# A change to a kernel

A Trainium2 kernel in Tile for eight cores. Each change is traced through the code before it is run; then its result is given, and at the end why.

## The inputs

From the reference program:

~~~python
D_MODEL = 1024
BATCH = 1
SEQ = 512
DEPTH = 2
GRID_W = 64
CTX_LEN = 256
D_MIX = D_MODEL
HEAD_DIM = 64
D_ATT = D_MIX // 4
D_RWKV = D_MIX // 4
D_POOL = D_MIX // 4
D_FOUR = D_MIX - D_ATT - D_RWKV - D_POOL
N_Q_HEADS = D_ATT // HEAD_DIM
N_KV_HEADS = 2
D_KV = N_KV_HEADS * HEAD_DIM
N_RWKV_HEADS = D_RWKV // HEAD_DIM
POOL_WINDOWS = (2, 4, 8, 16)
N_POOL_GROUPS = 4
POOL_GROUP = D_POOL // N_POOL_GROUPS
N_FOUR_GROUPS = 4
FOUR_GROUP = D_FOUR // N_FOUR_GROUPS
DECAY_RANK = 32
ICL_RANK = 32
GATE_RANK = 64
D_FF = 2816
Q_BLOCK = 128
ROPE_THETA = 10000.0
LN_EPS = 1e-5
QK_EPS = 1e-6
GN_EPS = 64e-5
N_SUB = 3
DEEPNORM_ALPHA = (2 * DEPTH) ** 0.25
DEEPNORM_BETA = (8 * DEPTH) ** -0.25
SPLIT_SIZES = (D_ATT, D_KV, D_KV, D_RWKV, D_RWKV, D_RWKV, D_RWKV, D_POOL, D_FOUR)
D_IN = D_ATT + 2 * D_KV + 4 * D_RWKV + D_POOL + D_FOUR
kernel_name = "hybrid_headgroup_dit_block"
F32 = jnp.float32
~~~

The reference program's inputs, by name, type and shape, before any split over the cores:

~~~text
x: bfloat16 [1, 512, 1024]
c: bfloat16 [1, 1024]
ctx: bfloat16 [1, 256, 1024]
c_ctx: bfloat16 [1024]
w_mod: bfloat16 [2, 1024, 9216]
b_mod: bfloat16 [2, 9216]
ln_g: bfloat16 [2, 3, 1024]
ln_b: bfloat16 [2, 3, 1024]
w_ffn_in: bfloat16 [2, 2, 1024, 5632]
w_ffn_out: bfloat16 [2, 2, 2816, 1024]
w_in: bfloat16 [2, 1024, 2048]
q_norm_g: bfloat16 [2, 64]
k_norm_g: bfloat16 [2, 64]
rwkv_mu: bfloat16 [2, 6, 256]
decay_w0: bfloat16 [2, 2, 256]
decay_w1: bfloat16 [2, 2, 256, 32]
decay_w2: bfloat16 [2, 2, 32, 256]
icl_a0: bfloat16 [2, 2, 256]
icl_a1: bfloat16 [2, 2, 256, 32]
icl_a2: bfloat16 [2, 2, 32, 256]
gate_g1: bfloat16 [2, 256, 64]
gate_g2: bfloat16 [2, 64, 256]
k_k: bfloat16 [2, 256]
k_a: bfloat16 [2, 256]
r_k: bfloat16 [2, 4, 64]
gn_g: bfloat16 [2, 256]
gn_b: bfloat16 [2, 256]
pool_w: bfloat16 [2, 4, 64, 64]
pool_scale: bfloat16 [2, 256]
fourier_w: bfloat16 [2, 256, 256]
w_out: bfloat16 [2, 1024, 1024]
~~~

## The kernel

This version passes the check below. Parts that the changes do not touch are left out, as marked.

~~~python
import math
import numpy as np
import concourse.bass as bass
from concourse import mybir
F32, F16, BF, I32 = mybir.dt.float32, mybir.dt.float16, mybir.dt.bfloat16, mybir.dt.int32
A, O, AX_X = mybir.ActivationFunctionType, mybir.AluOpType, mybir.AxisListType.X
G8 = [list(range(8))]
ALL, HEAD = ("core_a", "core_b", "hbm"), ("core_a", "core_b")
ALPHA = 4.0 ** 0.25
CDEC = -math.exp(-0.5)
YS = 1.0 / 64
PSB = {"F": 2, "D": 2, "Q": 2, "A": 2}
# ... lines 13 to 59 left out
        st, ic = (strict, incl) if d == 0 else (strict.T, incl.T)
# ... lines 61 to 77 left out
def kernel(tc, ins, outs):
    nc = tc.nc
    V, S, T, GP, SP = nc.vector, nc.scalar, nc.tensor, nc.gpsimd, nc.sync
# ... lines 81 to 93 left out
    from contextlib import ExitStack
    es = ExitStack()
    with es:
# ... lines 97 to 102 left out
        def ps(shape, dt=F32, tag="Q"):
            n = 1
            for q in shape[1:]:
                n *= q
            full = pp.tile([128, 512 if dt == F32 else 1024], dt, tag="ps" + tag, name="ps" + tag, bufs=PSB[tag])
            v = full[0:shape[0], 0:n]
            if len(shape) == 3:
                v = v.rearrange("p (a b) -> p a b", a=shape[1])
            elif len(shape) == 4:
                v = v.rearrange("p (a b c) -> p a b c", a=shape[1], b=shape[2])
            return v
# ... lines 114 to 133 left out
        class Arena:
# ... lines 135 to 139 left out
            def t(self, shape, dt, name, at=None):
# ... lines 141 to 150 left out
                nm = f"{name}_{uid[0]}"
# ... lines 152 to 291 left out
        def run(g):
            for _ in g:
                pass
# ... lines 295 to 314 left out
        def rsqrt(y, v, tmp):
# ... lines 316 to 318 left out
            for _ in range(2):
# ... lines 320 to 339 left out
        def post2(r, p, l, j, st, nxt):
# ... lines 341 to 350 left out
            if nxt is not None:
                gg, bb, _ = mods[nxt[0]]
# ... lines 353 to 366 left out
        def ffn_run(jobs, hooks={}, tail=(), fin=None, fill=(), pre={}):
            AA.reset()
            fb = [{"sl": [AA.t([128, 256], F32, "silu") for _ in range(2)], "act": AA.t([128, 3, 256], F16, "act"),
                   "snd": AA.t([128, 8, 8, 32], F16, "snd"), "rcv": AA.t([128, 8, 8, 32], F16, "rcv")} for _ in range(2)]
            def gu(i, m):
                l, j, st, _ = jobs[i]
# ... lines 373 to 382 left out
            def dn(i):
                l, j, st, _ = jobs[i]
                wd, bu, ga = wdn[l, j], fb[i % 2], mods[l][2]
                for k in range(8):
                    if k % 2 == 0:
                        py = ps([128, 2, 8, 32], tag="D")
# ... lines 389 to 397 left out
            def psum_(i):
                l, j, st, _ = jobs[i]
# ... lines 400 to 408 left out
            with tc.manual_schedule(engines=MAN):
                n = len(jobs)
                fills = list(fill)
                def step():
                    for f in list(fills):
                        if next(f, 1) == 1:
                            fills.remove(f)
                for i in range(n):
# ... lines 417 to 426 left out
                    next(d_)
                    if i:
                        p = stats(rs)
                    run(d_)
# ... lines 431 to 435 left out
                for g in fills:
                    run(g)
# ... lines 438 to 536 left out
        def mixer(l, last, nxt):
# ... lines 538 to 550 left out
            KD = {}
            for kind, nc_, tg in (("c", 2, "D"), ("l", 4, "F")):
# ... lines 553 to 559 left out
            kc, kl = KD["c"], KD["l"]
            pj = {}
            tb = {"tanh": None, "pre": None}
            def setup():
                V.memset(kc.zB[H0, :, 0:1], 0.0)
                V.memset(kc.zB[H1, :, 129:130], 0.0)
                V.memset(kl.zB[H0, :, 0:1], 0.0)
                V.memset(kl.zB[H1, :, 257:258], 0.0)
                for o in (kc, kl):
                    V.memset(o.p2p[:, 0:1], 0.0)
                    V.memset(o.p2p[:, 2 * o.N + 1:2 * o.N + 2], 0.0)
            def proj(st):
                hh = hT[st]
                o = kc if st == "c" else kl
# ... lines 574 to 606 left out
                if st == "b":
                    V.tensor_copy(kl.zB[H1, :, 0:1], kl.zB[H0, :, 256:257])
                    V.tensor_copy(kl.zB[H0, :, 257:258], kl.zB[H1, :, 1:2])
# ... lines 610 to 627 left out
            def projt(st):
                hh = hT[st]
                i0 = {"a": 0, "b": 2, "c": 4}[st]
                qk, vpf = at["qk"], at["vpf"]
                for i in (i0, i0 + 1):
                    p = ps([128, 320], tag="A")
                    for k in range(8):
                        T.matmul(p, hh[:, k, 128 * (i % 2):128 * (i % 2) + 128], W_[:, k, 0:320], start=k == 0, stop=k == 7)
                    V.tensor_copy(qk[:, i, :], p[:, 0:128])
                    S.copy(vpf[:, i, :], p[:, 128:320])
                    yield
            def qkprep(st):
                i0 = {"a": 0, "b": 2, "c": 4}[st]
                r = slice(2 * i0, 2 * i0 + 4)
                qk = at["qk"][:].rearrange("p i (q c) -> p (i q) c", q=2)[:, r]
                t1, t2, ss = at["qt1"][:, r], at["qt2"][:, r], at["ss"]
                GP.tensor_tensor(t2, qk, qk, O.mult)
                yield
                V.tensor_reduce(ss[:, 0, r], t2, AX_X, O.add)
                yield
                GP.tensor_tensor(t1, qk, d["gc"][:].rearrange("p i q c -> p (i q) c")[:, r], O.mult)
                sw = lambda a, e: a.rearrange("p a (i e) -> p a i e", e=2)[:, :, :, e]
                gs12 = d["gs"][:].rearrange("p i q c -> p (i q) c")[:, r]
                for e in range(2):
                    GP.tensor_tensor(sw(t2, e), sw(qk, 1 - e), sw(gs12, e), O.mult)
                GP.tensor_tensor(t1, t1, t2, O.add)
                ex(S.activation(ss[:, 1, r], ss[:, 0, r], A.Ln, scale=1.0 / 64, bias=eps_t[:, 1:2]))
                ex(S.activation(ss[:, 1, r], ss[:, 1, r], A.Exp, scale=-0.5))
                yield
                V.tensor_tensor(at["qk16"][:, r], t1, bc(ss[:, 1, r], 2, 64), O.mult)
                yield
                p = ps([128, 256], F16, tag="A")
                for i in range(2):
                    g_(T.transpose(p[0:64, 128 * i:128 * i + 128], at["qk16"][:, 2 * (i0 + i) + 1, :], eye[:]))
                yield
                S.copy(at["kT"][:, 128 * i0:128 * i0 + 256], p[0:64, :])
                yield
# ... lines 665 to 720 left out
            def gatebonus(o):
                kn, N = o.kind, o.N
                sendC = at["sendC"]
                if kn == "c" and last:
                    V.memset(sendC[0:64, :, :, 64:96], 0.0)
                    return
                r_, v_ = o.rkv[:, 0, :], o.rkv[:, 2, :]
                sg_ = RA.t([128, 2 * N], F16, "sg" + kn, RA.pos["s2" + kn])
                V.tensor_scalar(sg_[64:128, :], o.th[64:128, :], 0.5, 0.5, O.mult, O.add)
                p = ps([128, 2 * N], tag="Q")
                g_(T.matmul(p[0:64], d["w2"][64:128, :], sg_[64:128, :], start=True, stop=True))
                yield
                if kn == "l":
                    S.mul(sgt(sendC[0:64, :, 1, 0:64]), gst(p[0:64]), 0.5)
                else:
                    S.mul(sendC[0:64, :, 1, 64:96], st8(p[0:64]), 0.5)
                yield
                pr = RA.t([128, N], F16, "prod" + kn)
                V.tensor_tensor(pr[:], r_, o.kd[:], O.mult)
                p = ps([128, N], tag="Q")
                for hf in range(2):
                    g_(T.matmul(p[hrow(hf), :], d["rkb"][hrow(hf), :], pr[hrow(hf), :], start=True, stop=True))
                yield
                for hf in range(2):
                    if kn == "l":
                        V.tensor_tensor(sendC[0:64, :, 0, 32 * hf:32 * hf + 32], st8(p[hrow(hf), :]), st8(v_[hrow(hf), :]), O.mult)
                    else:
                        V.tensor_tensor(sendC[0:64, 4 * hf:4 * hf + 4, 0, 64:96], st4(p[hrow(hf), :]), st4(v_[hrow(hf), :]), O.mult)
                yield
            def gram(o):
# ... lines 751 to 787 left out
                o.TB = [[RA.t([128, 2, 2, 64], F16, f"TB{q}" + kn) for q in range(nq)] for _ in range(2)]
# ... lines 789 to 811 left out
            def gram2(o):
                n, tg, kn, cn = o.n, o.tg, o.kind, o.cn
                gt = "Q" if kn == "l" else "D"
# ... lines 815 to 858 left out
            def merges(o):
                n, tg, kn = o.n, o.tg, o.kind
                nq = n // 2
                o.TTf = RA.t([64, 2, n, 64], F16, "TTf" + kn)
                Yb = [RA.t([128, 2, 64], F16, f"Y{q}" + kn) for q in range(nq)]
                for lv in range(1, 6):
                    pys = []
                    for q in range(nq):
                        tb = o.TB[(lv - 1) % 2][q]
                        py = ps([128, 2, 64], tag=tg)
                        for c in range(2):
                            for hf in range(2):
                                rows = hrow(hf)
                                T.matmul(py[rows, c, :], o.LM[lv][rows, 2 * q + c, :], tb[rows, 0, c, :], start=True, stop=True)
                        pys.append(py)
                    yield
                    for q in range(nq):
                        S.copy(Yb[q][:], pys[q])
                    yield
                    pts = []
                    for q in range(nq):
                        tb, Y = o.TB[(lv - 1) % 2][q], Yb[q]
                        pt = ps([128, 2, 2, 64], tag=tg)
                        for w in ((1,) if lv == 5 else (0, 1)):
                            for c in range(2):
                                for hf in range(2):
                                    rows = hrow(hf)
                                    if w:
                                        T.matmul(pt[rows, 1, c, :], Y[rows, c, :], tb[rows, 1, c, :], start=True, stop=True)
                                    else:
                                        T.matmul(pt[rows, 0, c, :], tb[rows, 1, c, :], Y[rows, c, :], start=True, stop=True)
                        pts.append(pt)
                    yield
                    for q in range(nq):
                        tb, pt = o.TB[(lv - 1) % 2][q], pts[q]
                        if lv < 5:
                            V.tensor_tensor(o.TB[lv % 2][q][:], pt, tb[:], O.add)
                        else:
                            for hf in range(2):
                                V.tensor_tensor(o.TTf[:, hf, 2 * q:2 * q + 2, :], pt[hrow(hf), 1], tb[hrow(hf), 1], O.add)
                    yield
# ... lines 900 to 905 left out
            def trans(o):
                n, tg, kn = o.n, o.tg, o.kind
                TTff = o.TTf[:].rearrange("p h c k -> p (h c) k")
                m = 2 * n
                UVa, UVb = o.UVa, o.UVb
                W1a, W1b = RA.t([64, m, 64], F16, "W1a" + kn, RA.pos["AR" + kn]), RA.t([64, m, 64], F16, "W1b" + kn, RA.pos["AR" + kn] + 128 * m)
                for b in range(m // 4):
                    p = ps([128, 4, 2, 64], tag=tg)
                    sl = slice(4 * b, 4 * b + 4)
                    for q in range(4):
                        T.matmul(p[0:64, q], TTff[:, 4 * b + q, :], o.AXf[:, 4 * b + q, :], start=True, stop=True)
                    S.activation(W1a[:, sl, :], p[0:64, :, 0, :], A.Copy, scale=d0[0:64])
                    V.tensor_scalar(UVa[0:64, sl, :], p[0:64, :, 1, :], d0[0:64], None, O.mult)
                    S.activation(W1b[:, sl, :], p[0:64, :, 0, :], A.Copy, scale=d1[0:64])
                    V.tensor_scalar(UVb[0:64, sl, :], p[0:64, :, 1, :], d1[0:64], None, O.mult)
                    yield
                o.MT = MT = RA.t([64, m, 64], F32, "MT" + kn, RA.pos["zA" + kn])
                o.NN = NN = RA.t([64, m, 64], F32, "NN" + kn, RA.pos["q1" + kn])
                o.W1 = W1 = RA.t([64, m, 64], F16, "W1" + kn, RA.pos["Fc" + kn])
                for b in range(m // 4):
                    pm, pn = ps([128, 4, 64], tag="D"), ps([128, 4, 64], tag=tg)
                    for q in range(4):
                        fa = 4 * b + q
                        fb = m - 1 - fa
                        T.matmul(pm[0:64, q, :], W1a[:, fa, :], o.BKtf[0:64, fa, :], start=True, stop=False)
                        T.matmul(pm[0:64, q, :], W1b[:, fb, :], o.BKtf[0:64, fb, :], start=False, stop=True)
                    for q in range(4):
                        fa = 4 * b + q
                        fb = m - 1 - fa
                        T.matmul(pn[0:64, q, :], o.BKtf[:, fa, :], UVa[:, fa, :], start=True, stop=False)
                        T.matmul(pn[0:64, q, :], o.BKtf[:, fb, :], UVb[:, fb, :], start=False, stop=True)
                    V.tensor_tensor(MT[:, 4 * b:4 * b + 4, :], pm[0:64], o.Dg[:, 4 * b:4 * b + 4, :], O.add)
                    S.copy(NN[:, 4 * b:4 * b + 4, :], pn[0:64])
                    yield
                GP.tensor_tensor(W1[:], W1a[:], W1b[:], O.add)
                GP.tensor_tensor(o.UVf[0:64], UVa[0:64], UVb[0:64], O.add)
                o.Hs = RA.t([64, m, 64], F32, "Hs" + kn, RA.pos["lw" + kn])
                o.Hs16 = RA.t([64, m, 64], F16, "Hs16" + kn, RA.pos["fk" + kn])
            def readq(o):
                n, kn = o.n, o.kind
                m = 2 * n
                o.Qa, o.Qb = RA.t([64, m, 64], F16, "Qa" + kn, RA.pos["hid" + kn]), RA.t([64, m, 64], F16, "Qb" + kn, RA.pos["Yq" + kn])
                for hf in range(2):
                    p = ps([128, n, 64], tag="Q")
                    for c in range(n):
                        f = n * hf + c
                        T.matmul(p[0:64, c, :], o.W1[:, f, :], o.GM[0:64, f, 64:128], start=True, stop=False)
                        T.matmul(p[0:64, c, :], eye[:, hrow(hf)], o.R0[:, c, :], start=False, stop=True)
                    yield
                    sl = slice(n * hf, n * hf + n)
                    S.activation(o.Qa[:, sl, :], p[0:64], A.Copy, scale=d0[0:64])
                    S.activation(o.Qb[:, sl, :], p[0:64], A.Copy, scale=d1[0:64])
                    yield
                o.pr = []
                for b in range(m // 4):
                    p = ps([128, 256], tag=o.tg)
                    for i in range(4):
                        f = 4 * b + i
                        T.matmul(p[0:64, 64 * i:64 * i + 64], o.UVf[:, f, :], o.GM[:, f, 64:128], start=i == 0, stop=False)
                    o.pr.append(p)
                    yield
# ... lines 967 to 971 left out
            def chain(o, rd):
                m = 2 * o.n
                tg = "D" if o.kind == "l" else o.tg
                for st in range(m - 1):
                    dst = o.Hs[:, st + 1, :]
                    if st == 0 and o.kind == "c":
                        V.memset(o.Hs[:, 0, :], 0.0)
                        V.tensor_copy(dst, o.NN[:, 0, :])
                    else:
                        p = ps([128, 64], tag=tg)
                        T.matmul(p[0:64, :], o.MT[:, st, :], o.Hs[:, st, :], start=True, stop=True)
                        yield
                        V.tensor_tensor(dst, p[0:64, :], o.NN[:, st, :], O.add)
                    if rd:
                        S.copy(o.Hs16[:, st, :], o.Hs[:, st, :])
                    yield
                    if rd and st and st >= rd:
                        for x in range(0 if st == rd else st - 1, st):
                            readst(o, x)
            def readout(o, s0):
                n, m, sendB = o.n, 2 * o.n, at["sendB"]
                if o.kind == "c" and last:
                    V.memset(sendB[:, :, 64:96], 0.0)
                    return
                if s0 == m - 1 or s0 == 0:
                    S.copy(o.Hs16[:, s0:m, :], o.Hs[:, s0:m, :])
                else:
                    S.copy(o.Hs16[:, m - 1:m, :], o.Hs[:, m - 1:m, :])
                for x in range(s0, m):
                    readst(o, x)
                for b in range(m // 4):
                    off = 64 if o.kind == "c" else 32 * b
                    (S.copy if b == 0 else V.tensor_copy)(sendB[0:64, :, off:off + 32], st8(o.pr[b][0:64, :]))
            def fourpool(kind):
                sendA, sendB, vpf = at["sendA"], at["sendB"], at["vpf"]
                i0, n, W = (0, 4, 512) if kind == "l" else (4, 2, 256)
                if kind == "c" and last:
                    V.memset(sendA[:, :, 64:96], 0.0)
                    V.memset(at["sendC"][64:128, :, 0, 64:96], 0.0)
                    return
                for w in range(2):
                    tb = ((dftl, dftc), (bandl, bandc))[w][kind == "c"]
                    co = (128, 64)[w]
                    fu = AA.t([64, W], F16, f"fu{w}" + kind)
                    p = ps([128, W], tag="Q")
                    for i in range(n):
                        g_(T.matmul(p[0:64, :], vpf[:, i0 + i, co:co + 64], tb[:, i, :], start=i == 0, stop=i == n - 1))
                    yield
                    S.copy(fu[:], p[0:64, :])
                    yield
                    p = ps([128, W], tag="Q")
                    g_(T.matmul(p[64:128, :], (dfth, d["pw"])[w][:], fu[:], start=True, stop=True))
                    yield
                    dst = (at["sendC"][:, :, 0, :], sendA)[w]
                    ov, iv = (sgt(dst[64:128, :, 0:64]), gst(p[64:128, :])) if kind == "l" else (dst[64:128, :, 64:96], st8(p[64:128, :]))
                    if w:
                        S.activation(ov, iv, A.Copy, scale=sc[64:128, 11:12])
                    else:
                        S.copy(ov, iv)
                    yield
            def att_alloc():
                at["qT"] = AA.t([64, 384], F16, "qT")
                at["atb"] = {nm: [AA.t(sh, dt, nm) for _ in range(2)] for nm, sh, dt in (("mx", [128, 2], F32), ("nm", [128, 1], F32), ("ssum", [128, 2], F32), ("pe", [128, 768], F16), ("rs", [128, 1], F32), ("pT", [128, 6, 128], F16))}
            def attend(j):
# ... lines 1036 to 1073 left out
                    T.transpose(p[:, i, :], pe[:, 128 * i:128 * i + 128], eye[:])
                yield
                V.tensor_copy(pT[:, i0:6, :], p[:, i0:6, :])
                yield
                po_ = ps([128, 128], tag="Q")
                for i in range(i0, 6):
                    T.matmul(po_[0:64, :], vpf[:, i, 0:64], pT[:, i, :], start=i == i0, stop=i == 5)
                yield
                ov = st4(po_[0:64, :])
                if j < 2:
                    S.activation(sendA[0:64, 4 * j:4 * j + 4, 0:32], ov, A.Copy, scale=d0[0:64])
                    S.activation(sendA[0:64, 4 * j:4 * j + 4, 32:64], ov, A.Copy, scale=d1[0:64])
                else:
                    S.activation(sendA[0:64, 0:4, 64:96], ov, A.Copy, scale=d0[0:64])
                    S.activation(sendA[0:64, 4:8, 64:96], ov, A.Copy, scale=d1[0:64])
                yield
            def weave(main, fills, lead=0):
                fills = list(fills)
                def step():
                    while fills:
                        try:
                            next(fills[0])
                            return
                        except StopIteration:
                            fills.pop(0)
                for _ in range(lead):
                    step()
                for _ in main:
                    step()
                return fills
            def seq(*gens):
                for g in gens:
                    yield from g
            def call(f, *a):
                f(*a)
                return
                yield
            fk = {}
            def ex(x):
                if tb["pre"] is not None:
                    after(x, tb["pre"])
                return x
            def th_(x):
                if tb["tanh"] is not None:
                    after(x, tb["tanh"])
                return x
            def begin():
                setup()
                run(proj("c"))
            def mid1():
                fk["c"] = feat(kc)
                projt_alloc()
                next(fk["c"])
                run(projt("c"))
            def lanes(main, gens, w=1):
                gens = list(gens)
                for _ in main:
                    for _ in range(w):
                        for g in list(gens):
                            if next(g, 1) == 1:
                                gens.remove(g)
                return gens
            def expset():
                S.preload_act_table_set("natural_log_exp_and_others")
            def mid2():
                run(seq(proj("a"), projt("a")))
                run(fk["c"])
                expset()
                fk["kc"] = seq(gram(kc), gram2(kc), merges(kc), trans(kc), chain(kc, 0), *([] if last else [readq(kc)]), call(readout, kc, 0))
                next(fk["kc"])
                pb = proj("b")
                next(pb)
                next(pb)
                next(fk["kc"])
                tb["tanh"] = S.preload_act_table_set("silu_and_others")
                run(pb)
            def rest():
                gate[0] = tb["mm"]
                run(feat(kl))
                tb["pre"] = S.preload_act_table_set("natural_log_exp_and_others")
# ... lines 1154 to 1180 stand in the diff
                    incs = [cc.remote_dma_broadcast_einops(x, y, remote_sem=cc.sems[i], rearrange="R p S f -> S p R f") for i, (x, y) in enumerate(pairs)]
                    for i, (x, y) in enumerate(pairs):
                        cc.wait_inc(cc.sems[i], incs[i], acquire=[x])
                if not last:
                    run(modulation(1, 0, 3, PA[:, 117:126]))
                post()
                gate[0] = None
            def sendc():
                a2a(at["rcC"][:].rearrange("p s a t -> p s (a t)"), at["sendC"][:].rearrange("p s a t -> p s (a t)"))
            def senda():
                a2a(at["rcA"][:], at["sendA"][:])
            def sendb():
                a2a(at["rcB"][:], at["sendB"][:])
            def post():
                sendA, sendB, sendC, rcA, rcB, rcC = [at[x] for x in ("sendA", "sendB", "sendC", "rcA", "rcB", "rcC")]
                AA.off = at["at0"]
                wa, wr, wF, w4 = wout[l]
                fA = AA.t([128, 4, 96], F16, "fA")
                pa = lambda t: t.rearrange("p (h e) t -> p h e t", e=2)
                bg = AA.t([128, 2, 2, 96], F32, "bg")
                y = AA.t([128, 2, 96], F16, "ysum")
                fF = AA.t([128, 4, 96], F16, "fF")
                fF2 = AA.t([128, 2, 96], F16, "fF2")
                ysq = AA.t([128, 192], BF, "ysq")
                gv = AA.t([128, 2, 192], F32, "gv")
                yn = AA.t([128, 2, 96], F32, "yn")
                fB = AA.t([128, 2, 96], F16, "fB")
                sts = ("a", "b") if last else GR
                TK = {"a": (0, 32), "b": (32, 64), "c": (64, 96)}
                W3 = 64 if last else 96
                r3 = AA.t([128, 8, W3], F32, "r3")
                t3 = AA.t([128, 8, W3], F32, "t3")
                rs3 = AA.t([128, 8, 2, W3], BF, "rs3")
                n3 = AA.t([128, 8, W3], F32, "n3")
                sm3 = AA.t([128, 4, W3], F32, "sm3")
                hs = {st: AA.t([128, 8, 32], F16, "h3" + st) for st in sts}
                with tc.manual_schedule(engines=MAN):
                    V.tensor_tensor(fF[64:128], pa(rcC[64:128, :, 0, :])[:, :, 0, :], pa(rcC[64:128, :, 0, :])[:, :, 1, :], O.add)
                    pc = rcC[0:64].rearrange("p (m h e) a t -> p m h e (a t)", m=2, h=2)
                    for h in range(2):
                        V.tensor_tensor(bg[hrow(h)].rearrange("p m a t -> p m (a t)"), pc[:, :, h, 0, :], pc[:, :, h, 1, :], O.add)
                    V.tensor_tensor(bg[:, :, 0, :], bg[:, :, 0, :], bc(PB[:, 22 + 2 * l:24 + 2 * l], 2, 96), O.add)
                    pF = ps([128, 2, 96])
                    for n in range(2):
                        for h in range(4):
                            T.matmul(pF[:, n, :], w4[64:128, h, 128 * n:128 * n + 128], fF[64:128, h, :], start=h == 0, stop=h == 3)
                    S.copy(fF2[:], pF)
                    po2 = [ps([128, 4, 96], tag="F") for _ in range(2)]
                    def outp(ph):
                        for m in range(8):
                            ms = slice(128 * m, 128 * m + 128)
                            ops = ([(wa[:, h, ms], fA[:, h, :]) for h in range(4)], [(wF[:, h, ms], fF2[:, h, :]) for h in range(2)], [(wr[:, h, ms], fB[:, h, :]) for h in range(2)])[ph]
                            for i, (w_, x_) in enumerate(ops):
                                T.matmul(po2[m // 4][:, m % 4, :], w_, x_, start=ph == 1 and i == 0 and m % 4 == 0, stop=ph == 2 and i == 1 and m % 4 == 3)
                    outp(1)
                    py_ = rcB[:].rearrange("p (m h e) t -> p m h e t", m=2, h=2)
                    for h in range(2):
                        V.tensor_tensor(y[hrow(h)], py_[0:64, :, h, 0, :], py_[0:64, :, h, 1, :], O.add)
                    f2 = lambda t: t.rearrange("p h t -> p (h t)")
                    S.activation(ysq[:], f2(y[:]), A.Square)
                    pm = ps([128, 192], tag="D")
                    pe2 = ps([128, 192], tag="D")
                    T.matmul(pm, onesg[:], f2(y[:]), start=True, stop=True)
                    T.matmul(pe2, onesgb[:], ysq[:], start=True, stop=True)
                    S.activation(gv[:, 0], pm, A.Square)
                    V.tensor_tensor(f2(yn[:]), f2(y[:]), pm, O.subtract)
                    V.tensor_tensor(gv[:, 1], pe2, gv[:, 0], O.subtract)
                    V.tensor_scalar(gv[:, 1], gv[:, 1], 0.0, None, O.max)
                    S.activation(gv[:, 0], gv[:, 1], A.Ln, bias=eps_t[:, 2:3])
                    S.activation(gv[:, 0], gv[:, 0], A.Exp, scale=-0.5)
                    V.tensor_tensor(fA[:], pa(rcA[:])[:, :, 0, :], pa(rcA[:])[:, :, 1, :], O.add)
                    V.tensor_tensor(yn[:], yn[:], bc(PB[:, 18 + 2 * l:20 + 2 * l], 2, 96), O.mult)
                    V.tensor_tensor(f2(yn[:]), f2(yn[:]), gv[:, 0], O.mult)
                    V.tensor_tensor(yn[:], yn[:], bg[:, :, 0, :], O.add)
                    V.tensor_tensor(fB[:], yn[:], bg[:, :, 1, :], O.mult)
                    outp(0)
                    outp(2)
                    ga = mods[l][2]
                    for mh in range(2):
                        ks = slice(4 * mh, 4 * mh + 4)
                        V.tensor_tensor(t3[:, ks, 0:64], po2[mh][:, :, 0:64], bc(ga[:, 0, 1, ks], 2, 64), O.mult)
                        if not last:
# ... lines 1263 to 1280 left out
                    gg, bb, _ = mods[nxt[0]]
                    for s_, t0, t1 in (((1, 64, 96),) if not last else ()) + ((0, 0, 64),):
# ... lines 1283 to 1302 left out
                    if not last:
# ... lines 1304 to 1325 left out
        with tc.manual_schedule(engines=MAN):
# ... lines 1327 to 1336 left out
            run(modulation(0, 0, 1, bmT[:]))
# ... lines 1338 to 1347 left out
            for st in GR:
                gg, bb, _ = mods[0]
# ... lines 1350 to 1401 left out
        def startfill():
# ... lines 1403 to 1408 left out
            run(modulation(0, 1, 3, PA[:, 111:117]))
# ... lines 1410 to 1441 left out
~~~

## The check

Each version is built for the chip and then run in the instruction-level simulator with its race detector on. The run must end, and the outputs must be finite and agree with the reference within bounds. A version can fail by a data race, a semaphore race, a deadlock, NaN or inf, wrong values, a read of memory that it has not written, or a refusal by the build. The simulator fills memory that was never written with NaN and refuses most reads of bytes that still belong to an earlier tile. Tile gives a tile its slot at its first write; tiles of one tag take their slots in the order in which the code first writes them, while other ready work may be reordered; a deadlock over slots is found when the kernel is built.

## Change 1, to the kernel above

~~~diff
--- before.py
+++ after.py
@@ -1154,27 +1154,27 @@
                 after(tb["pre"], kl.lasttanh)
                 run(gram(kl))
                 run(fk["kc"])
+                att_alloc()
+                def tail_():
+                    yield from merges(kl)
+                    yield from trans(kl)
+                    p = ps([128, 64], tag="D")
+                    T.matmul(p[0:64, :], kc.MT[:, 3, :], kc.Hs[:, 3, :], start=True, stop=True)
+                    V.tensor_tensor(kl.Hs[:, 0, :], p[0:64, :], kc.NN[:, 3, :], O.add)
+                    yield
+                    rq = readq(kl)
+                    next(rq)
+                    for _ in chain(kl, 4):
+                        next(rq, None)
+                        yield
+                    run(rq)
+                    readout(kl, 6)
                 run(gram2(kl))
-                run(merges(kl))
-                run(trans(kl))
-                p = ps([128, 64], tag="D")
-                T.matmul(p[0:64, :], kc.MT[:, 3, :], kc.Hs[:, 3, :], start=True, stop=True)
-                V.tensor_tensor(kl.Hs[:, 0, :], p[0:64, :], kc.NN[:, 3, :], O.add)
-                run(readq(kl))
-                run(chain(kl, 4))
-                readout(kl, 6)
-                run(projt("b"))
-                for st in ("c", "a", "b"):
-                    run(qkprep(st))
-                run(fourpool("c"))
-                run(gatebonus(kc))
-                run(fourpool("l"))
-                run(gatebonus(kl))
-                att_alloc()
-                if not last:
-                    run(attend(2))
-                run(attend(0))
-                run(attend(1))
+                att = seq(projt("b"), qkprep("c"), qkprep("a"), qkprep("b"), *([] if last else [attend(2)]))
+                oth = seq(fourpool("c"), gatebonus(kc), fourpool("l"), gatebonus(kl))
+                left = lanes(tail_(), [seq(att, attend(0), attend(1)), oth])
+                for g in left:
+                    run(g)
                 fl_ = lambda t: t.rearrange("p s a t -> p s (a t)")
                 pairs = [(fl_(at["rcC"][:]), fl_(at["sendC"][:])), (at["rcB"][:], at["sendB"][:]), (at["rcA"][:], at["sendA"][:])]
                 with tc.collective(replica_groups=G8, shared_outs=[x for x, _ in pairs], sems=3) as cc:
~~~

### Trace

1. The hunk, in order.
 - `att_alloc()` moves ahead of `gram2(kl)`. It touches the arena `AA` and the names `at["qT"]` and `at["atb"]`.
 - `tail_()` is new. It wraps merges, trans, the seed of `kl.Hs[:, 0, :]` (tag D), readq interleaved with chain, and `readout(kl, 6)`. PSUM tags F, D, Q.
 - `att` strings together `projt("b")`, three `qkprep` and `attend(2)` when not last. It writes `qk`, `vpf`, `kT`. Tags A and Q are visible.
 - `oth` strings together `fourpool("c")`, `gatebonus(kc)`, `fourpool("l")`, `gatebonus(kl)`. Tag Q; it reads `vpf` and writes `sendA` and `sendC`.
 - `lanes(tail_(), [...])` takes one step of each lane per yield of the tail. `for g in left: run(g)` drains the rest.
 - The collective after it is unchanged.

2. Does the readq/chain interleave leave `o.pr` or `Qa`/`Qb` missing at the first `readst`? For kl, n = 4 and m = 8. `readq` yields 2 + 2 for the halves and 1 + 1 for `m // 4 = 2` pr tiles, 6 in all. One `next(rq)` comes before the chain. In `chain(kl, 4)` each st yields twice (the `kind == "c"` arm is not taken), so st 0..4 give 10 yields before `readst(o, x)` for x in 0..3 at st = 4. That makes 11 advances of rq, and both pr tiles are appended at the sixth. The later reads at st = 5 and 6 take x = 4 and 5, and `readout(kl, 6)` takes 6 and 7. Closed by `next(rq, None)` followed by `yield`.

3. Is the chain's seed available? `run(fk["kc"])` finishes first, and its `chain(kc, 0)` fills `Hs[:, 1..3]`. `kc.MT[:, 3]` and `kc.NN[:, 3]` come from `trans(kc)`. `kl.Hs` is allocated at the end of `trans(kl)`, which `yield from trans(kl)` exhausts before the seed. Fine.

4. PSUM slots. Once readq has advanced, the two pr tiles hold both F slots until `readout`. The chain for kl takes `tg = "D"`, so it needs no F slot. The printed side lanes take A (`projt`, `qkprep`) and Q (`fourpool`, `gatebonus`, `po_`). Q is shared by readq, `oth` and attend with `PSB["Q"] = 2`. A third Q tile can wait on TensorE until an earlier one is read. In the printed lanes such a reader is a ScalarE or VectorE instruction that needs the matmuls issued before its yield. For example, `S.copy(fu[:], p[0:64, :])` needs only the four matmuls before it. No cycle appears in those lines. The tags at the head of `attend` are left out, so they support no claim.

5. Are banks shared wrongly by open accumulation groups? The pr tiles open with `start=i == 0` and stay open, but each `ps` call takes a full 2 KiB tile (512 fp32). The Trainium skill's PSUM page says `first_mm` clears bits within one bank × the quadrants written. Side-lane groups sit in other banks and cannot clear the pr bits.

6. Now the lanes' data dependence, layer with `last` false. Tail yield 1: lane 0 runs `projt("b")` for i = 2 and lane 1 starts `fourpool("c")`, whose matmuls read `vpf[:, 4 + i, ...]` for i = 0, 1. `run(projt("c"))` in `mid1` wrote those. `fourpool("c")` yields 4 times for each w, 8 in all, and `gatebonus(kc)` yields 4. So `fourpool("l")` starts at about step 13, when `projt("b")` (2 steps) is long finished. vpf indices 0..3 are written. This layer is in order.

7. Same lanes with `last` true. Does `fourpool("l")` still start after `projt("b")`? `fourpool("c")` enters `if kind == "c" and last:`, does two memsets and returns with no yield. `gatebonus(kc)` enters `if kn == "c" and last:`, does one memset and returns with no yield. `seq` is `for g in gens: yield from g`, so an exhausted generator costs no step. The first `next` on `oth` therefore runs straight into `fourpool("l")`.

8. Step 1 of `lanes` by hand for that case. `for _ in main` gets the first yield of `merges(kl)` at lv = 1. `for g in list(gens)` then does:
 - Lane 0: `projt("b")` has i0 = 2 and loops `for i in (i0, i0 + 1)`. With i = 2 it issues 8 matmuls, `V.tensor_copy(qk[:, 2, :], ...)`, `S.copy(vpf[:, 2, :], p[:, 128:320])`, then `yield`. The yield is inside the loop, so i = 3 is not done.
 - Lane 1: memsets, then `fourpool("l")` with i0, n, W = 0, 4, 512 and w = 0, co = 128. It issues `T.matmul(p[0:64, :], vpf[:, i0 + i, co:co + 64], tb[:, i, :], ...)` for i = 0, 1, 2, 3. The fourth reads `vpf[:, 3, 128:192]`.
 The line that writes `vpf[:, 3, :]` is emitted at step 2, on the next advance of lane 0.

9. Could anything else have written `vpf[:, 3, :]` in this layer? The printed writers are the `projt` calls: "c" gives 4 and 5, "a" gives 0 and 1, "b" gives 2 and 3. `projt_alloc()` is called in `mid1` of each mixer, and its body is left out; no printed line fills block 3. The earlier call order had `run(projt("b"))` finished before any `fourpool`. Tile derives dependencies from the traced order, so the read is not made to wait on a write traced later; it is placed before it. The gate of `g_` concerns `gate[0] = tb["mm"]`, an instruction recorded earlier, and cannot make a matmul depend on a copy not yet emitted.

10. What the read sees: arena bytes for block 3 that this layer's vpf has not written, either untouched or holding an earlier tenant. That is a read of unwritten or foreign data on every schedule. If the simulator let old finite bytes through, the Fourier group for tokens of block 3 would be wrong in every column of `fu`, since the contraction sums all four blocks, and the outcome would be wrong values instead.

11. Remaining places. For w = 1 the pool matmuls of `fourpool("l")` come four steps later, with block 3 written. `qkprep("b")` follows `projt("b")` within one lane. `attend(0)` and `attend(1)` follow all of `att`. `gatebonus(kl)` writes `sg_` at `RA.pos["s2l"]` earlier than before, at about step 9 when last is true. Whether a live gram tile sits there lies in lines left out. `left` is drained before `pairs` is sent.

12. Weighing. The readq/chain interleave and the visible PSUM tags hold up. The certain fault is the last layer's `fourpool("l")`, which reads `vpf[:, 3, 128:192]` one lane step before `projt("b")` writes it, because both "c" parts return without yielding. The forecast is a refused read of bytes not yet written for that tile, with wrong values as the second possibility.

Verdict before the run: it reads memory that it has not written, or goes out of bounds (chance of passing: 6 in 100).

### Result

The version read memory that it had not written, or went out of bounds.

~~~text
concourse.bass_interp.WorkerFailure: Worker process crashed during simulation: 1 (exit code 1), 2 (exit code 1), 3 (exit code 1), 4 (exit code 1), 5 (exit code 1), 6 (exit code 1), 7 (exit code 1), 8 (exit code 1)
Worker 1 raised RuntimeError: Attempt to read data for sbuf tensor vpf_233_3511 (id: 383) accessed memory that's potentially conflicting with
- silu_221_2540 (line 152, id: 328)
(The other workers' errors are in this exception's `r
~~~

## Trying a fix

Steps 8 to 10 found it: with `last` true the first `fourpool("l")` step reads `vpf[:, 3]` unwritten. The message's read tensor is `vpf_233_3511` (id 383), whose bytes still belong to `silu_221_2540` (line 152, id 328). The message is cut. `projt("b")` must finish before both lanes.

~~~diff
--- before.py
+++ after.py
@@ -1171,5 +1171,6 @@
                     readout(kl, 6)
                 run(gram2(kl))
-                att = seq(projt("b"), qkprep("c"), qkprep("a"), qkprep("b"), *([] if last else [attend(2)]))
+                run(projt("b"))
+                att = seq(qkprep("c"), qkprep("a"), qkprep("b"), *([] if last else [attend(2)]))
                 oth = seq(fourpool("c"), gatebonus(kc), fourpool("l"), gatebonus(kl))
                 left = lanes(tail_(), [seq(att, attend(0), attend(1)), oth])
~~~

Both blocks 2 and 3 of `vpf` are written before `lanes` starts, so every `fourpool("l")` read follows its writes for either value of `last`, and the weaving stays. No tile is added. Lane 0 moves two steps earlier, which shifts the meetings on tag Q. The larger risk is a hidden one: `gatebonus(kl)` places its tile at `RA.pos["s2l"]` during merges, perhaps over live bytes. Chance of passing: 77 in 100.

The patched version passed the check.

The pass confirms that emitting both blocks of `projt("b")` before `lanes` cures the fault; the patched version was not run on a chip. It gives up the weaving of those two `projt("b")` steps with the tail. The cause's "must finish before both lanes" is too strong: in the other lane only the `fourpool("l")` reads need it, and with `last` false the failing order already met that; `qkprep("b")` and the `attend` calls follow `projt("b")` in its own lane. The forecast's worry about bytes at `RA.pos["s2l"]` rested on left-out lines.

## Why change 1 failed

The deciding rule comes from how Tile tracks accesses: a read waits for the writes traced before it, and for none traced after it. Before the change, the call `run(projt("b"))` stood ahead of `run(fourpool("c"))`, so both copies were traced first for either value of `last`. A chip would be harmed: the matmul could contract old silu bytes, and `S.copy(fu[:], p[0:64, :])` carries the result into the Fourier output.

The trace in hindsight. Steps 7 and 8 decided it. The result settles step 10's doubt in favour of an earlier tenant's bytes and a refused read. Step 6's count holds: `fourpool("c")` yields 8 times and `gatebonus(kc)` 4 times, so `fourpool("l")` starts at step 13 when `last` is false. Step 4 left the tags at the head of `attend` open, and step 11 the tile under `sg_`; the pass of the patched version shows that neither fails the check in the patched order.

To carry over. When straight calls become lanes stepped by yields, count the yields of each generator for every flag value, early returns included, and check that each read in one lane is emitted after its write in another.
